# Two-layer trunk with latent attention, gated recurrence, pooling and squared-ReLU feed-forward

A Trainium2 kernel in Tile, and a series of changes to it. Each change is traced through the code, then its result is given.

Each of the two layers runs a mixer (a gated linear recurrence, windowed pooling and eight-head latent attention), a gated merge with an output projection, and a squared-ReLU feed-forward block, all added into the resident tile `x`. Most weights stream in through `chunk`, which loads a `raw` tile (three slots) and splits it into `whi` and `wlo` float32r tiles (two slots each); `dense` then adds the products hi·hi, hi·lo and lo·hi in PSUM. The PSUM tags are `acc` with three slots, `o` with one, `s` and `t` with two each; these eight one-bank tiles fill the eight banks per partition that the Trainium skill's page "PSUM — Partial Sum Buffer" gives. Short-lived SBUF values share the six-slot tag `tmp`, and many of the mixer's other values share the tags `z`, `e` and `v`. No semaphore is written by hand: data dependences, slot releases and the code order of first writes within each tag order the work.

## The inputs

The reference program's inputs, by name, type and shape:

~~~text
x: float32 [1, 512, 1024]
g_mix: float32 [2, 1024]
w_in: float32 [2, 1024, 4256]
w_pool_grp: float32 [2, 4, 64, 64]
pool_scale: float32 [2, 256]
w_pool_proj: float32 [2, 256, 1024]
g_q: float32 [2, 384]
w_q_up: float32 [2, 384, 768]
g_kv: float32 [2, 256]
w_kv_up: float32 [2, 256, 1024]
w_mla_o: float32 [2, 512, 1024]
conv_w: float32 [2, 4, 256]
conv_b: float32 [2, 256]
w_lru_a: float32 [2, 4, 64, 64]
b_lru_a: float32 [2, 256]
w_lru_x: float32 [2, 4, 64, 64]
b_lru_x: float32 [2, 256]
lru_lambda: float32 [2, 256]
w_lru_proj: float32 [2, 256, 1024]
b_gate: float32 [2, 3072]
w_out: float32 [2, 1024, 1024]
g_ffn: float32 [2, 1024]
w_ff1: float32 [2, 1024, 4096]
w_ff2: float32 [2, 4096, 1024]
g_final: float32 [1024]
~~~

## The kernel

This version passes the check below.

~~~python
from contextlib import ExitStack
import numpy as np
import concourse.bass as bass
import concourse.tile as tile
from concourse import mybir
from concourse._compat import with_exitstack
F32 = mybir.dt.float32
F32R = mybir.dt.float32r
AF = mybir.ActivationFunctionType
ALU = mybir.AluOpType
PSUM = bass.MemoryType.PSUM
P = 128
D = 1024
S = 512
L = 2
KB = D // P
NH = 8
NOPE = 64
ROPE = 32
DV = 64
QR = 384
KVR = 256
LRU = 256
POOL = 256
FF = 4096
EPS = 1e-6
ROPE_THETA = 10000.0
QK_SCALE = float((NOPE + ROPE) ** -0.5)
NEG = -1.0e30
HALVES = 2
FB = FF // P // HALVES
C_CKV, C_KR, C_QL, C_LRU, C_POOL = 0, 2, 3, 6, 8
C_K, C_V, C_SMALL, C_Q, C_MIX = 10, 11, 12, 13, 17
C_OUT = C_MIX + 4 * KB
C_FF = C_OUT + KB
FF_STEP = FB + 2 * KB
NCH = C_FF + HALVES * FF_STEP
V_GMIX, V_GQ, V_GKV, V_PSC, V_CW, V_CB = 0, 8, 11, 13, 15, 23
V_BA, V_BX, V_BG, V_LAM, V_GFF = 25, 27, 29, 53, 55
NV = 63
NVEC = L * NV + KB
K_CSE, K_CSO, K_MASK, K_ID, K_ONE, K_ROT, K_CNT, K_INV = 0, 512, 1024, 1536, 1664, 1792, 1920, 1952
NCONST = 1954
@with_exitstack
def trunk(ctx: ExitStack, tc, x_in, wts, vecs, consts, out):
    nc = tc.nc
    pool = lambda name, bufs=1, **kw: ctx.enter_context(tc.tile_pool(name=name, bufs=bufs, **kw))
    const = pool("const")
    xpool = pool("xpool")
    xsp = pool("xsp")
    wpool = pool("wpool")
    tmpp = pool("tmpp")
    ps = pool("ps", space=PSUM)
    def f(ap):
        return ap.bitcast(F32)
    cst = const.tile([P, NCONST], F32, name="cst")
    vec = const.tile([P, NVEC], F32, name="vec")
    x = xpool.tile([P, KB, S], F32, name="x")
    cse, cso = cst[:, K_CSE:K_CSE + S], cst[:, K_CSO:K_CSO + S]
    mask = cst[:, K_MASK:K_MASK + S]
    ident = cst[:, K_ID:K_ID + P]
    ones = const.tile([P, P], F32R, name="ones")
    rot = const.tile([P, P], F32R, name="rot")
    epst = const.tile([P, 1], F32, name="epst")
    hb = const.tile([P, L, 28], F32, name="hb")
    sp4 = const.tile([P, L, 2], F32, name="sp4")
    nsp4 = const.tile([P, L, 2], F32, name="nsp4")
    def vcol(l, c, n=1):
        return vec[:, l * NV + c:l * NV + c + n]
    def acc(name, tag="acc", bufs=3):
        return ps.tile([P, S], F32, tag=tag, bufs=bufs, name=name)
    def tmp(name, dt=F32):
        return tmpp.tile([P, S], dt, tag="tmp", bufs=6, name=name)
    def matmuls(dst, terms):
        n = len(terms)
        for i, (a, b) in enumerate(terms):
            nc.tensor.matmul(dst, lhsT=a, rhs=b, start=(i == 0), stop=(i == n - 1))
    def three(ah, al, bh, bl):
        return [(ah, bh), (ah, bl), (al, bh)]
    loaded = {}
    def load(l, c, cols=1024, off=0):
        raw = wpool.tile([P, 1024], F32, tag="raw", bufs=3, name=f"raw{l}_{c}")
        nc.sync.dma_start(raw[:, :cols], wts[l, c, :, off:off + cols])
        return raw
    def chunk(l, c, cols=1024, off=0):
        raw = loaded.pop((l, c), None)
        if raw is None:
            raw = load(l, c, cols, off)
        hi = wpool.tile([P, 1024], F32R, tag="whi", bufs=2, name=f"whi{l}_{c}")
        lo = wpool.tile([P, 1024], F32R, tag="wlo", bufs=2, name=f"wlo{l}_{c}")
        nc.scalar.copy(hi[:, :cols], raw[:, :cols])
        nc.vector.tensor_tensor(lo[:, :cols], raw[:, :cols], f(hi[:, :cols]), op=ALU.subtract)
        return hi, lo
    def blk(t, k):
        return t[:, k * P:(k + 1) * P]
    def dense(dst, w, acts, off=0):
        terms = []
        for k, (h, lo_) in enumerate(acts):
            terms += three(blk(w[0], off + k), blk(w[1], off + k), h, lo_)
        matmuls(dst, terms)
    def split(src, hi, lo, scale=None):
        if scale is None:
            nc.scalar.copy(hi, src)
            nc.vector.tensor_tensor(lo, src, f(hi), op=ALU.subtract)
        else:
            nc.scalar.activation(hi, src, AF.Copy, scale=scale)
            nc.vector.scalar_tensor_tensor(lo, src, scale, f(hi), op0=ALU.mult, op1=ALU.subtract)
    def sumsq(blocks, name):
        s = tmpp.tile([P, S], F32, tag="ssq", bufs=2, name=f"ssq{name}")
        for i, b in enumerate(blocks):
            if i == 0:
                nc.scalar.activation(s, b, AF.Square)
            else:
                q = tmp(f"sq{name}{i}")
                nc.scalar.activation(q, b, AF.Square)
                nc.gpsimd.tensor_tensor(s, s, q, op=ALU.add)
        return s
    def rsqrt_mean(s, n, dst, name):
        h, lo = tmp(f"nh{name}", F32R), tmp(f"nl{name}", F32R)
        split(s, h, lo)
        tot = acc(f"tot{name}", "o", 1)
        matmuls(tot, [(ones, h), (ones, lo)])
        y, t = tmp(f"ny{name}"), tmp(f"nt{name}")
        nc.scalar.activation(y, tot, AF.Abs_reciprocal_sqrt, bias=epst, scale=1.0 / n)
        nc.scalar.activation(t, y, AF.Square)
        nc.vector.scalar_tensor_tensor(t, tot, n * EPS, t, op0=ALU.add, op1=ALU.mult)
        nc.vector.tensor_scalar(t, t, -0.5 / n, 1.5, op0=ALU.mult, op1=ALU.add)
        nc.vector.tensor_tensor(dst, y, t, op=ALU.mult)
    def sumsq_x(name):
        return sumsq([x[:, k, :] for k in range(KB)], name)
    def norm_x(name, r, s):
        rsqrt_mean(s, D, r, name)
    def rstd_tile(name):
        return tmpp.tile([P, S], F32, tag="rstd", bufs=2, name=f"rstd{name}")
    def gained(l, col, name):
        res = []
        for k in range(KB):
            h = xsp.tile([P, S], F32R, tag="xh", bufs=KB, name=f"xh{name}{k}")
            lo = xsp.tile([P, S], F32R, tag="xl", bufs=KB, name=f"xl{name}{k}")
            split(x[:, k, :], h, lo, vcol(l, col + k))
            res.append((h, lo))
        return res
    def setup():
        nc.scalar.dma_start(vec, vecs)
        nc.sync.dma_start(x[:, 0, :], x_in[0])
        loaded[0, 0] = load(0, 0)
        for k in range(1, KB):
            nc.sync.dma_start(x[:, k, :], x_in[k])
        loaded[0, 1] = load(0, 1)
        nc.sync.dma_start(cst, consts)
        nc.vector.memset(epst, EPS)
        nc.vector.memset(f(ones), 1.0)
    def setup_late():
        nc.vector.tensor_copy(rot, cst[:, K_ROT:K_ROT + P])
    def setup_vectors():
        for l in range(L):
            nc.vector.tensor_scalar(hb[:, l, :], vcol(l, V_BA, 28), 0.5, None, op0=ALU.mult)
        lam = const.tile([P, L, 2], F32, name="lam")
        for l in range(L):
            nc.vector.tensor_copy(lam[:, l, :], vcol(l, V_LAM, 2))
        z = const.tile([P, L, 2], F32, name="z")
        r = const.tile([P, L, 2], F32, name="r")
        s2 = const.tile([P, L, 2], F32, name="s2")
        pl = const.tile([P, L, 2], F32, name="pl")
        nc.scalar.activation(z, lam, AF.Abs)
        nc.scalar.activation(z, z, AF.Exp, scale=-1.0)
        nc.vector.tensor_scalar(r, z, 2.0, None, op0=ALU.add)
        nc.vector.reciprocal(r, r)
        nc.vector.tensor_tensor(z, z, r, op=ALU.mult)
        nc.vector.tensor_tensor(s2, z, z, op=ALU.mult)
        nc.vector.tensor_scalar(pl, s2, 1.0 / 15.0, 1.0 / 13.0, op0=ALU.mult, op1=ALU.add)
        for d in (11.0, 9.0, 7.0, 5.0, 3.0, 1.0):
            nc.vector.tensor_tensor(pl, pl, s2, op=ALU.mult)
            nc.vector.tensor_scalar(pl, pl, 1.0 / d, None, op0=ALU.add)
        nc.vector.tensor_tensor(pl, pl, z, op=ALU.mult)
        nc.vector.tensor_scalar(lam, lam, -1.0, 0.0, op0=ALU.mult, op1=ALU.max)
        nc.vector.tensor_scalar(pl, pl, 8.0, None, op0=ALU.mult)
        nc.vector.scalar_tensor_tensor(sp4, lam, 4.0, pl, op0=ALU.mult, op1=ALU.add)
        nc.vector.tensor_scalar(nsp4, sp4, -1.0, None, op0=ALU.mult)
    def mixer(l, mix, rstd, ssq, xs):
        ot = [tuple(mix.tile([P, S], F32R, tag="ot", bufs=8, name=f"ot{l}_{p}{c}") for c in "hl") for p in range(4)]
        ly = [tuple(mix.tile([P, S], F32R, tag="ly", bufs=4, name=f"ly{l}_{b}{c}") for c in "hl") for b in range(2)]
        py = [tuple(mix.tile([P, S], F32R, tag="py", bufs=4, name=f"py{l}_{b}{c}") for c in "hl") for b in range(2)]
        with ExitStack() as st:
            at = st.enter_context(tc.tile_pool(name=f"at{l}", bufs=1))
            def project(c):
                a = acc(f"in{l}_{c}")
                dense(a, chunk(l, c), xs)
                return a
            def scaled(a, dst):
                nc.vector.tensor_tensor(dst, a, rstd, op=ALU.mult)
            def latent_in(a, tag, b):
                z = at.tile([P, S], F32, tag="z", bufs=7, name=f"z{tag}{l}_{b}")
                scaled(a, z)
                return z
            def latent_norm(zs, gcol, width, tag):
                n = len(zs)
                r = tmp(f"r{tag}{l}")
                rsqrt_mean(sumsq(zs, f"{tag}{l}"), width, r, f"{tag}{l}")
                res = []
                for b in range(n):
                    h = at.tile([P, S], F32R, tag=tag, bufs=2 * n, name=f"{tag}h{l}_{b}")
                    lo = at.tile([P, S], F32R, tag=tag, bufs=2 * n, name=f"{tag}l{l}_{b}")
                    nc.vector.tensor_tensor(zs[b], zs[b], r, op=ALU.mult)
                    split(zs[b], h, lo, vcol(l, gcol + b))
                    res.append((h, lo))
                return res
            a0, a1 = project(C_CKV), project(C_CKV + 1)
            norm_x(f"m{l}", rstd, ssq)
            if l == 0:
                setup_late()
                setup_vectors()
            zc = [latent_in(a0, "ckv", 0), latent_in(a1, "ckv", 1)]
            kra = project(C_KR)
            kr = tmp(f"kr{l}")
            scaled(kra, kr)
            zq = [latent_in(project(C_QL), "ql", 0)]
            ckv = latent_norm(zc, V_GKV, KVR, "ckv")
            nc.vector.tensor_tensor(kr, kr, cso, op=ALU.mult)
            krh, krl = tmp(f"krh{l}", F32R), tmp(f"krl{l}", F32R)
            split(kr, krh, krl)
            zq.append(latent_in(project(C_QL + 1), "ql", 1))
            kt = [tuple(at.tile([P, S], F32R, name=f"kt{l}_{e}{c}") for c in "hl") for e in range(2)]
            nope = [slice(0, 64), slice(64, 128)]
            rope = [slice(64, 128), slice(0, 64)]
            kra = acc(f"kra{l}", "o", 1)
            matmuls(kra, [(rot, krh), (rot, krl)])
            for e in range(2):
                r = rope[e]
                split(kra[r], kt[e][0][r], kt[e][1][r])
            zq.append(latent_in(project(C_QL + 2), "ql", 2))
            def lru_tile(name, dt=F32):
                return at.tile([P, S], dt, tag="v", bufs=8, name=name)
            def lru_in(b):
                z = at.tile([P, S + 8], F32, tag="e", bufs=5, name=f"lz{l}_{b}")
                nc.vector.memset(z[:, 0:8], 0.0)
                scaled(project(C_LRU + b), z[:, 8:])
                u = at.tile([P, S], F32, tag="z", bufs=7, name=f"lu{l}_{b}")
                cw = lambda j: vcol(l, V_CW + 2 * j + b)
                nc.vector.tensor_scalar(u, z[:, 8:8 + S], cw(3), vcol(l, V_CB + b), op0=ALU.mult, op1=ALU.add)
                for j in (2, 1, 0):
                    o = 8 - (3 - j)
                    nc.vector.scalar_tensor_tensor(u, z[:, o:o + S], cw(j), u, op0=ALU.mult, op1=ALU.add)
                return u
            def lru(b, u):
                uh, ul = tmp(f"uh{l}_{b}", F32R), tmp(f"ul{l}_{b}", F32R)
                split(u, uh, ul)
                ra, rx = acc(f"ra{l}_{b}", "s", 2), acc(f"rx{l}_{b}", "s", 2)
                dense(ra, small, [(uh, ul)], b)
                dense(rx, small, [(uh, ul)], 2 + b)
                tr, ti = lru_tile(f"tr{l}_{b}"), lru_tile(f"ti{l}_{b}")
                nc.scalar.activation(tr, ra, AF.Tanh, bias=hb[:, l, b:b + 1], scale=0.5)
                nc.scalar.activation(ti, rx, AF.Tanh, bias=hb[:, l, 2 + b:3 + b], scale=0.5)
                av, th = lru_tile(f"av{l}_{b}"), lru_tile(f"th{l}_{b}")
                sc, ns = sp4[:, l, b:b + 1], nsp4[:, l, b:b + 1]
                nc.scalar.activation(av, tr, AF.Exp, bias=ns, scale=ns)
                nc.scalar.activation(th, tr, AF.Tanh, bias=sc, scale=sc)
                nc.vector.tensor_scalar(tr, th, 1.0, None, op0=ALU.add)
                nc.vector.reciprocal(tr, tr)
                nc.vector.tensor_tensor(th, th, tr, op=ALU.mult)
                nc.scalar.activation(th, th, AF.Sqrt, scale=0.5)
                nc.vector.scalar_tensor_tensor(ti, ti, 1.0, u, op0=ALU.add, op1=ALU.mult)
                nc.vector.tensor_tensor(th, th, ti, op=ALU.mult)
                nc.vector.tensor_tensor_scan(u, av, th, 0.0, op0=ALU.mult, op1=ALU.add)
                split(u, *ly[b])
            def pool_in(b):
                z = at.tile([P, S + 8], F32, tag="e", bufs=5, name=f"pz{l}_{b}")
                nc.gpsimd.memset(z[:, 0:8], 0.0)
                scaled(project(C_POOL + b), z[:, 8:])
                wins = (1, 2) if b == 0 else (1, 2, 4, 8)
                cur = z
                for n, w in enumerate(wins):
                    part = slice(64, 128) if n == len(wins) - 1 else slice(0, 128)
                    nxt = at.tile([P, S + 8], F32, tag="e", bufs=5, name=f"win{l}_{b}{n}")
                    if n < len(wins) - 1:
                        nc.gpsimd.memset(nxt[:, 0:8], 0.0)
                    else:
                        nc.gpsimd.tensor_copy(nxt[0:64, 8:], cur[0:64, 8:])
                    nc.gpsimd.tensor_tensor(nxt[part, 8:], cur[part, 8:], cur[part, 8 - w:8 - w + S], op=ALU.add)
                    cur = nxt
                cnt = cst[:, K_CNT + 16 * b:K_CNT + 16 * b + 16]
                nc.gpsimd.tensor_tensor(cur[:, 8:24], cur[:, 8:24], cnt, op=ALU.mult)
                m = tmp(f"pm{l}_{b}")
                nc.vector.scalar_tensor_tensor(m, cur[:, 8:], cst[:, K_INV + b:K_INV + b + 1], z[:, 8:],
                                               op0=ALU.mult, op1=ALU.subtract)
                split(m, *py[b])
            def pool_out(b):
                w = chunk(l, C_SMALL, 128, 512 + b * P)
                a = acc(f"pa{l}_{b}", "o", 1)
                dense(a, w, [py[b]])
                split(a, *py[b], vcol(l, V_PSC + b))
            small = tuple(lru_tile(f"small{l}{c}", F32R) for c in "hl")
            split(load(l, C_SMALL, 512)[:, :512], *small)
            u0 = lru_in(0)
            qlat = latent_norm(zq, V_GQ, QR, "ql")
            u1 = lru_in(1)
            pool_in(0)
            lru(0, u0)
            pool_in(1)
            lru(1, u1)
            wv = chunk(l, C_V)
            v = []
            for t in range(4):
                a = acc(f"va{l}_{t}")
                terms = []
                for k in range(2):
                    h, lo = ckv[k]
                    terms += three(blk(h, t), blk(lo, t), wv[0][:, k * S:(k + 1) * S], wv[1][:, k * S:(k + 1) * S])
                matmuls(a, terms)
                vv = tuple(at.tile([P, S], F32R, tag="v", bufs=8, name=f"v{l}_{t}{c}") for c in "hl")
                split(a, *vv)
                v.append(vv)
            wk = chunk(l, C_K)
            pt = [at.tile([P, 13, P], F32R, name=f"pt{l}{c}") for c in "hl"]
            for c in range(2):
                nc.vector.memset(f(pt[c][:, 11, :]), 0.0)
            for h in range(NH):
                if h in (1, 2):
                    pool_out(h - 1)
                e, pr = h % 2, h // 2
                if e == 0:
                    wq = chunk(l, C_Q + pr, 768)
                    a = acc(f"ka{l}_{pr}")
                    dense(a, wk, ckv, 2 * pr)
                    for o in range(2):
                        r = nope[o]
                        split(a[r], kt[o][0][r], kt[o][1][r])
                a = acc(f"qa{l}_{h}")
                dense(a, wq, qlat, 3 * e)
                q = tmp(f"q{l}_{h}")
                nc.vector.tensor_tensor(q, a, cso if e else cse, op=ALU.mult)
                qh, ql = (at.tile([P, S], F32R, tag="z", bufs=7, name=f"qt{l}_{h}{c}") for c in "hl")
                split(q, qh, ql)
                kh, kl = kt[e]
                stat = at.tile([P, 8], F32, tag="stat", bufs=3, name=f"stat{l}_{h}")
                probs = []
                for i in range(4):
                    n, nn = (i + 1) * P, max((i + 1) * P, 256)
                    sc = ps.tile([P, S], F32, tag="s", bufs=2, name=f"s{l}_{h}{i}")
                    matmuls(sc[:, :nn], three(blk(qh, i), blk(ql, i), kh[:, :nn], kl[:, :nn]))
                    p = at.tile([P, S + 8], F32, tag="e", bufs=5, name=f"p{l}_{h}{i}")
                    nc.vector.tensor_tensor_reduce(
                        out=p[:, :n], in0=sc[:, :n], in1=mask[:, S - n:], op0=ALU.add, op1=ALU.min,
                        scale=-QK_SCALE, scalar=3.0e38, accum_out=stat[:, i:i + 1])
                    nc.scalar.activation(p[:, :n], p[:, :n], AF.Exp, bias=stat[:, i:i + 1], scale=-1.0,
                                         accum_out=stat[:, 4 + i:5 + i])
                    nc.vector.reciprocal(stat[:, 4 + i:5 + i], stat[:, 4 + i:5 + i])
                    nc.vector.tensor_scalar(p[:, :n], p[:, :n], stat[:, 4 + i:5 + i], None, op0=ALU.mult)
                    probs.append(p)
                for i in range(4):
                    n = i + 1
                    tp = ps.tile([P, 4, P], F32, tag="t", bufs=2, name=f"t{l}_{h}{i}")
                    for j in range(n):
                        nc.tensor.transpose(tp[:, j, :], blk(probs[i], j), ident)
                    dst = [pt[c][:, i:i + 3 * i + 1:3, :] for c in range(2)]
                    split(tp[:, :n, :], *dst)
                o = ps.tile([P, S], F32, tag="o", bufs=1, name=f"o{l}_{h}")
                cols = slice(pr * P, (pr + 1) * P)
                for j in range(4):
                    q0 = min(j, 2)
                    rh, rl = (pt[c][:, 3 * j + q0:3 * j + 4, :] for c in range(2))
                    for m, (aa, bb) in enumerate(three(v[j][0][:, cols], v[j][1][:, cols], rh, rl)):
                        nc.tensor.matmul(o[:, q0 * P:], lhsT=aa, rhs=bb, start=(j == 0 and m == 0), stop=(j == 3 and m == 2))
                r = nope[e]
                split(o[r], ot[pr][0][r], ot[pr][1][r])
        return py, ot, ly
    def merge(l, mg, rstd, xs, branches):
        res = []
        for j in range(KB):
            gates = []
            for b in range(3):
                a = acc(f"ga{l}_{j}{b}")
                dense(a, chunk(l, C_MIX + 4 * j + b), xs)
                g = tmp(f"g{l}_{j}{b}")
                nc.vector.tensor_tensor(g, a, rstd, op=ALU.mult)
                nc.scalar.activation(g, g, AF.Tanh, bias=hb[:, l, 4 + 8 * b + j:5 + 8 * b + j], scale=0.5)
                gates.append(g)
            w = chunk(l, C_MIX + 4 * j + 3)
            off = 0
            for b, br in enumerate(branches):
                a = acc(f"pj{l}_{j}{b}")
                dense(a, w, br, off)
                off += len(br)
                nc.vector.scalar_tensor_tensor(gates[b], gates[b], 1.0, a, op0=ALU.add, op1=ALU.mult)
            nc.gpsimd.tensor_tensor(gates[0], gates[0], gates[1], op=ALU.add)
            nc.gpsimd.tensor_tensor(gates[0], gates[0], gates[2], op=ALU.add)
            h = mg.tile([P, S], F32R, tag="mgh", bufs=KB, name=f"mgh{l}_{j}")
            lo = mg.tile([P, S], F32R, tag="mgl", bufs=KB, name=f"mgl{l}_{j}")
            split(gates[0], h, lo, 0.5)
            res.append((h, lo))
        return res
    def add_x(j, a):
        nc.vector.tensor_tensor(x[:, j, :], x[:, j, :], a, op=ALU.add)
    setup()
    for l in range(L):
        xs = gained(l, V_GMIX, f"m{l}")
        rstd, ssq = rstd_tile(f"m{l}"), sumsq_x(f"m{l}")
        with ExitStack() as st:
            mix = st.enter_context(tc.tile_pool(name=f"mix{l}", bufs=1))
            branches = mixer(l, mix, rstd, ssq, xs)
            with ExitStack() as st2:
                mg = st2.enter_context(tc.tile_pool(name=f"mg{l}", bufs=1))
                merged = merge(l, mg, rstd, xs, branches)
                for j in range(KB):
                    a = acc(f"wo{l}_{j}")
                    dense(a, chunk(l, C_OUT + j), merged)
                    add_x(j, a)
        xs = gained(l, V_GFF, f"f{l}")
        rstd, ssq = rstd_tile(f"f{l}"), sumsq_x(f"f{l}")
        with ExitStack() as st:
            ffp = st.enter_context(tc.tile_pool(name=f"ff{l}", bufs=1))
            for hf in range(HALVES):
                base = C_FF + hf * FF_STEP
                act = []
                first = acc(f"f1{l}_{hf}0")
                dense(first, chunk(l, base), xs)
                if hf == 0:
                    norm_x(f"f{l}", rstd, ssq)
                for m in range(FB):
                    a = first
                    if m:
                        a = acc(f"f1{l}_{hf}{m}")
                        dense(a, chunk(l, base + m), xs)
                    t = tmp(f"ft{l}_{hf}{m}")
                    nc.vector.scalar_tensor_tensor(t, a, 0.0, rstd, op0=ALU.max, op1=ALU.mult)
                    h = ffp.tile([P, S], F32R, tag="ah", bufs=FB + 2, name=f"ah{l}_{hf}{m}")
                    lo = ffp.tile([P, S], F32R, tag="al", bufs=FB + 2, name=f"al{l}_{hf}{m}")
                    nc.scalar.activation(h, t, AF.Square)
                    nc.gpsimd.tensor_tensor(t, t, t, op=ALU.mult)
                    nc.vector.tensor_tensor(lo, t, f(h), op=ALU.subtract)
                    act.append((h, lo))
                for j in range(KB):
                    a = acc(f"f2{l}_{hf}{j}")
                    w0 = chunk(l, base + FB + 2 * j)
                    w1 = chunk(l, base + FB + 2 * j + 1)
                    terms = []
                    for k in range(FB):
                        w, kk = (w0, k) if k < 8 else (w1, k - 8)
                        terms += three(blk(w[0], kk), blk(w[1], kk), *act[k])
                    matmuls(a, terms)
                    add_x(j, a)
    rstd = rstd_tile("fin")
    norm_x("fin", rstd, sumsq_x("fin"))
    for k in range(KB):
        y = tmp(f"y{k}")
        nc.vector.scalar_tensor_tensor(y, x[:, k, :], vec[:, L * NV + k:L * NV + k + 1], rstd, op0=ALU.mult, op1=ALU.mult)
        nc.sync.dma_start(out[k], y)
def _blocks(w):
    k, m = w.shape
    return w.reshape(k // P, P, m // P, P).transpose(2, 1, 0, 3).reshape(m // P, P, k)
def _pack_weights(a):
    f = np.float32
    wts = np.zeros((L, NCH, P, 1024), f)
    o_q = POOL
    o_kv = o_q + QR
    o_kr = o_kv + KVR
    o_lru = o_kr + ROPE
    o_g = o_lru + LRU
    half = ROPE // 2
    for l in range(L):
        w = a["w_in"][l]
        kr = w[:, o_kr:o_lru]
        ks = np.concatenate([kr[:, half:], kr[:, :half]], 1)
        wi = np.concatenate([w[:, o_kv:o_kr], kr, ks, kr, ks, w[:, o_q:o_kv], w[:, o_lru:o_g], w[:, :o_q]], 1)
        wts[l, :10] = _blocks(wi)
        kv = a["w_kv_up"][l].reshape(KVR, NH, NOPE + DV)
        wts[l, C_K] = _blocks(kv[:, :, :NOPE].reshape(KVR, NH * NOPE)).transpose(1, 0, 2).reshape(P, 1024)
        wts[l, C_V] = kv[:, :, NOPE:].reshape(2, P, NH * DV).transpose(1, 0, 2).reshape(P, 1024)
        sm = wts[l, C_SMALL]
        for n, name in enumerate(("w_lru_a", "w_lru_x", "w_pool_grp")):
            for g in range(4):
                c = (2 * n + g // 2) * P + (g % 2) * 64
                sm[(g % 2) * 64:(g % 2) * 64 + 64, c:c + 64] = a[name][l, g]
        wq = a["w_q_up"][l].reshape(QR, NH, NOPE + ROPE)
        for h in range(NH):
            n_, r_ = wq[:, h, :NOPE], wq[:, h, NOPE:]
            s_ = np.concatenate([r_[:, half:], r_[:, :half]], 1)
            b = _blocks(np.concatenate([r_, s_, n_] if h % 2 else [n_, r_, s_], 1))
            wts[l, C_Q + h // 2, :, (h % 2) * QR:(h % 2 + 1) * QR] = b[0]
        gb = _blocks(w[:, o_g:])
        pp, mo, lp = (_blocks(a[n][l]) for n in ("w_pool_proj", "w_mla_o", "w_lru_proj"))
        for j in range(KB):
            for b in range(3):
                wts[l, C_MIX + 4 * j + b] = gb[8 * b + j]
            wts[l, C_MIX + 4 * j + 3] = np.concatenate([pp[j], mo[j], lp[j]], 1)
        wts[l, C_OUT:C_OUT + KB] = _blocks(a["w_out"][l])
        f1 = _blocks(a["w_ff1"][l])
        f2 = _blocks(a["w_ff2"][l])
        for hf in range(HALVES):
            base = C_FF + hf * FF_STEP
            wts[l, base:base + FB] = f1[hf * FB:(hf + 1) * FB]
            part = f2[:, :, hf * FB * P:(hf + 1) * FB * P]
            for j in range(KB):
                wts[l, base + FB + 2 * j] = part[j, :, :1024]
                wts[l, base + FB + 2 * j + 1] = part[j, :, 1024:]
    return wts
def _pack_vectors(a):
    vec = np.zeros((P, NVEC), np.float32)
    def put(c, v):
        n = v.size // P
        vec[:, c:c + n] = v.reshape(n, P).T
    for l in range(L):
        o = l * NV
        for c, name in ((V_GMIX, "g_mix"), (V_GQ, "g_q"), (V_GKV, "g_kv"), (V_PSC, "pool_scale"), (V_CW, "conv_w"),
                        (V_CB, "conv_b"), (V_BA, "b_lru_a"), (V_BX, "b_lru_x"), (V_BG, "b_gate"),
                        (V_LAM, "lru_lambda"), (V_GFF, "g_ffn")):
            put(o + c, a[name][l])
    put(L * NV, a["g_final"])
    return vec
def _constants():
    f = np.float32
    c = np.zeros((P, NCONST), f)
    inv = np.power(f(ROPE_THETA), -np.arange(0, ROPE, 2, dtype=f) / f(ROPE)).astype(f)
    ang = (np.arange(S, dtype=f)[:, None] * inv[None, :]).astype(f).astype(np.float64)
    cos, sin = np.cos(ang).T, np.sin(ang).T
    cs = np.concatenate([cos, cos, -sin, sin], 0)
    c[:, K_CSE:K_CSE + S] = np.concatenate([np.ones((64, S)), cs], 0)
    c[:, K_CSO:K_CSO + S] = np.concatenate([cs, np.ones((64, S))], 0)
    q, k = np.arange(P)[:, None], np.arange(P)[None, :]
    c[:, K_MASK + S - P:K_MASK + S] = np.where(k <= q, 0.0, NEG)
    c[:, K_ID:K_ID + P] = np.eye(P)
    c[:, K_ONE:K_ONE + P] = 1.0
    c[:, K_ROT:K_ROT + P] = (q < 64) & (q % 32 == k % 32)
    win = np.repeat(np.array([[2, 4], [8, 16]]), 64, axis=1)
    for b in range(2):
        w = win[b][:, None]
        t = np.arange(16)[None, :]
        c[:, K_CNT + 16 * b:K_CNT + 16 * b + 16] = w / np.minimum(t + 1, w)
        c[:, K_INV + b] = 1.0 / win[b]
    return c
def kernel(**inputs):
    import concourse.bacc as bacc
    from concourse.bass_utils import run_bass_kernel_spmd
    a = {k: np.asarray(v) for k, v in inputs.items()}
    arrays = {
        "x_in": np.ascontiguousarray(a["x"][0].T).reshape(KB, P, S),
        "wts": _pack_weights(a),
        "vecs": _pack_vectors(a),
        "consts": _constants(),
    }
    nc = bacc.Bacc("TRN2", target_bir_lowering=False, num_devices=1, dynamic_dma_scratch_size=1024)
    args = [nc.dram_tensor(n, v.shape, F32, kind="ExternalInput").ap() for n, v in arrays.items()]
    args.append(nc.dram_tensor("out", (KB, P, S), F32, kind="ExternalOutput").ap())
    with tile.TileContext(nc) as tc:
        trunk(tc, *args)
    r = run_bass_kernel_spmd(nc, [arrays], core_ids=[0])
    o = r.results[0]["out"]
    return np.ascontiguousarray(o.reshape(D, S).T)[None]
~~~

## The check

Each version is built for the chip and then run in the instruction-level simulator with its race detector on. The run must end, and the outputs must be finite and agree with the reference within bounds. A version can fail by a data race (a PSUM bank conflict among them), a semaphore race, a deadlock, NaN or inf, wrong values, a read of memory that it has not written, or a refusal by the build. The simulator fills memory that was never written with NaN and refuses most reads of bytes that still belong to an earlier tile. Tile gives a tile its slot at its first write; tiles of one tag take their slots in the order in which the code first writes them, while other ready work may be reordered; a deadlock over slots is found when the kernel is built.

## Change 1, to the kernel above

This one passes the check and is taken as given; some later changes start from it.

~~~diff
--- before.py
+++ after.py
@@ -294,9 +294,9 @@
             u0 = lru_in(0)
             qlat = latent_norm(zq, V_GQ, QR, "ql")
             u1 = lru_in(1)
-            pool_in(0)
+            m0 = pool_in(0)
             lru(0, u0)
-            pool_in(1)
+            m1 = pool_in(1)
             lru(1, u1)
             wv = chunk(l, C_V)
             v = []
~~~

## Change 2, to the kernel above

~~~diff
--- before.py
+++ after.py
@@ -469,8 +469,9 @@
         sm = wts[l, C_SMALL]
         for n, name in enumerate(("w_lru_a", "w_lru_x", "w_pool_grp")):
             for g in range(4):
-                c = (2 * n + g // 2) * P + (g % 2) * 64
-                sm[(g % 2) * 64:(g % 2) * 64 + 64, c:c + 64] = a[name][l, g]
+                i = g // 2 + 4 if n == 2 else 2 * (g // 2) + n
+                r = (g % 2) * 64
+                sm[r:r + 64, i * P + r:i * P + r + 64] = a[name][l, g]
         wq = a["w_q_up"][l].reshape(QR, NH, NOPE + ROPE)
         for h in range(NH):
             n_, r_ = wq[:, h, :NOPE], wq[:, h, NOPE:]
@@ -541,7 +542,7 @@
     nc = bacc.Bacc("TRN2", target_bir_lowering=False, num_devices=1, dynamic_dma_scratch_size=1024)
     args = [nc.dram_tensor(n, v.shape, F32, kind="ExternalInput").ap() for n, v in arrays.items()]
     args.append(nc.dram_tensor("out", (KB, P, S), F32, kind="ExternalOutput").ap())
-    with tile.TileContext(nc) as tc:
+    with tile.TileContext(nc, schedule_with_timeline_sim=True) as tc:
         trunk(tc, *args)
     r = run_bass_kernel_spmd(nc, [arrays], core_ids=[0])
     o = r.results[0]["out"]
~~~

The change reorders the blocks of the `C_SMALL` chunk in `_pack_weights`, interleaving `w_lru_a` and `w_lru_x`, and passes `schedule_with_timeline_sim=True` to `TileContext`. Two things are to be checked: whether the order chosen under the new flag lets every tile obtain its slot, and whether the offsets `b` and `2 + b` in `lru` select the `w_lru_a` and `w_lru_x` blocks of group pair `b`.

`trunk` is unchanged, so every tag keeps its tiles, its `bufs` and its order of first writes. The flag chooses only among ready work, and the next tile of a tag can lose its free slot to no other tile. At `h = 1`, for example, `wk` and `wq` hold both `whi` slots when `pool_out(0)` asks for a third. The last reader of `wq`, `dense(a, wq, qlat, 3 * e)`, writes an `acc` tile, while `pool_out` takes `o`, so that matmul runs and frees the slot.

In the packing, `2 * (g // 2) + n` puts `w_lru_a` in blocks 0 and 2 and `w_lru_x` in blocks 1 and 3. `lru` still calls `dense(ra, small, [(uh, ul)], b)` and `dense(rx, small, [(uh, ul)], 2 + b)`. For `b = 0`, `rx` reads block 2, which is `w_lru_a` of groups 2 and 3. For `b = 1`, `ra` reads block 1, which is `w_lru_x` of groups 0 and 1.

All four gate blocks lie inside the 512 loaded columns, so nothing is refused. One gate of each pair uses the wrong matrix, and the recurrence is finite but wrong.

Verdict: it gives wrong values.

Result: the version gave wrong values.

~~~text
output 0 (1, 512, 1024): relative error 2.408e-01 (under 2e-2 is asked for); farthest at (0, 445, 136): 1.2232946157455444 for 3.190518379211426
~~~

## Change 3, on top of change 1

~~~diff
--- before.py
+++ after.py
@@ -78,14 +78,14 @@
     def three(ah, al, bh, bl):
         return [(ah, bh), (ah, bl), (al, bh)]
     loaded = {}
-    def load(l, c, cols=1024, off=0):
+    def load(l, c, cols=1024):
         raw = wpool.tile([P, 1024], F32, tag="raw", bufs=3, name=f"raw{l}_{c}")
-        nc.sync.dma_start(raw[:, :cols], wts[l, c, :, off:off + cols])
+        nc.sync.dma_start(raw[:, :cols], wts[l, c, :, :cols])
         return raw
-    def chunk(l, c, cols=1024, off=0):
+    def chunk(l, c, cols=1024):
         raw = loaded.pop((l, c), None)
         if raw is None:
-            raw = load(l, c, cols, off)
+            raw = load(l, c, cols)
         hi = wpool.tile([P, 1024], F32R, tag="whi", bufs=2, name=f"whi{l}_{c}")
         lo = wpool.tile([P, 1024], F32R, tag="wlo", bufs=2, name=f"wlo{l}_{c}")
         nc.scalar.copy(hi[:, :cols], raw[:, :cols])
@@ -229,8 +229,6 @@
                 r = rope[e]
                 split(kra[r], kt[e][0][r], kt[e][1][r])
             zq.append(latent_in(project(C_QL + 2), "ql", 2))
-            def lru_tile(name, dt=F32):
-                return at.tile([P, S], dt, tag="v", bufs=8, name=name)
             def lru_in(b):
                 z = at.tile([P, S + 8], F32, tag="e", bufs=5, name=f"lz{l}_{b}")
                 nc.vector.memset(z[:, 0:8], 0.0)
@@ -246,12 +244,12 @@
                 uh, ul = tmp(f"uh{l}_{b}", F32R), tmp(f"ul{l}_{b}", F32R)
                 split(u, uh, ul)
                 ra, rx = acc(f"ra{l}_{b}", "s", 2), acc(f"rx{l}_{b}", "s", 2)
-                dense(ra, small, [(uh, ul)], b)
-                dense(rx, small, [(uh, ul)], 2 + b)
-                tr, ti = lru_tile(f"tr{l}_{b}"), lru_tile(f"ti{l}_{b}")
+                dense(ra, small, [(uh, ul)], 2 + b)
+                dense(rx, small, [(uh, ul)], 4 + b)
+                tr, ti = tmp(f"tr{l}_{b}"), tmp(f"ti{l}_{b}")
                 nc.scalar.activation(tr, ra, AF.Tanh, bias=hb[:, l, b:b + 1], scale=0.5)
                 nc.scalar.activation(ti, rx, AF.Tanh, bias=hb[:, l, 2 + b:3 + b], scale=0.5)
-                av, th = lru_tile(f"av{l}_{b}"), lru_tile(f"th{l}_{b}")
+                av, th = tmp(f"av{l}_{b}"), tmp(f"th{l}_{b}")
                 sc, ns = sp4[:, l, b:b + 1], nsp4[:, l, b:b + 1]
                 nc.scalar.activation(av, tr, AF.Exp, bias=ns, scale=ns)
                 nc.scalar.activation(th, tr, AF.Tanh, bias=sc, scale=sc)
@@ -283,14 +281,14 @@
                 m = tmp(f"pm{l}_{b}")
                 nc.vector.scalar_tensor_tensor(m, cur[:, 8:], cst[:, K_INV + b:K_INV + b + 1], z[:, 8:],
                                                op0=ALU.mult, op1=ALU.subtract)
-                split(m, *py[b])
-            def pool_out(b):
-                w = chunk(l, C_SMALL, 128, 512 + b * P)
+                mh, ml = tmp(f"pmh{l}_{b}", F32R), tmp(f"pml{l}_{b}", F32R)
+                split(m, mh, ml)
+                return mh, ml
+            def pool_out(b, m):
                 a = acc(f"pa{l}_{b}", "o", 1)
-                dense(a, w, [py[b]])
+                dense(a, small, [m], b)
                 split(a, *py[b], vcol(l, V_PSC + b))
-            small = tuple(lru_tile(f"small{l}{c}", F32R) for c in "hl")
-            split(load(l, C_SMALL, 512)[:, :512], *small)
+            small = chunk(l, C_SMALL, 768)
             u0 = lru_in(0)
             qlat = latent_norm(zq, V_GQ, QR, "ql")
             u1 = lru_in(1)
@@ -316,7 +314,7 @@
                 nc.vector.memset(f(pt[c][:, 11, :]), 0.0)
             for h in range(NH):
                 if h in (1, 2):
-                    pool_out(h - 1)
+                    pool_out(h - 1, (m0, m1)[h - 1])
                 e, pr = h % 2, h // 2
                 if e == 0:
                     wq = chunk(l, C_Q + pr, 768)
@@ -467,7 +465,7 @@
         wts[l, C_K] = _blocks(kv[:, :, :NOPE].reshape(KVR, NH * NOPE)).transpose(1, 0, 2).reshape(P, 1024)
         wts[l, C_V] = kv[:, :, NOPE:].reshape(2, P, NH * DV).transpose(1, 0, 2).reshape(P, 1024)
         sm = wts[l, C_SMALL]
-        for n, name in enumerate(("w_lru_a", "w_lru_x", "w_pool_grp")):
+        for n, name in enumerate(("w_pool_grp", "w_lru_a", "w_lru_x")):
             for g in range(4):
                 c = (2 * n + g // 2) * P + (g % 2) * 64
                 sm[(g % 2) * 64:(g % 2) * 64 + 64, c:c + 64] = a[name][l, g]
~~~

The change loads `small` once through `chunk`, keeps it and the split pool means for `pool_out`, moves the `lru` temporaries to `tmp`, reorders the packing and removes `lru_tile`. Two things are to be checked: whether the six `tmp` slots suffice while `m0` and `m1` wait through `lru`, and whether the two `whi` and `wlo` slots can serve `small`, `wk` and `wq` until `pool_out(1, m1)`.

`pool_in` returns `mh, ml`, two `tmp` tiles whose last reader is `dense(a, small, [m], b)` in `pool_out`. In `lru(1, u1)`, `m0` and `m1` hold four of the six slots. `uh` and `ul` take two and, after the gate matmuls, leave them to `tr` and `ti`. `av` is then a seventh tile, and the lines that finish with `tr` and `ti` need `th`, which follows `av`. Only `pool_out` could free a pair, and `pool_out(0, m0)` comes first. Its `pa` tile follows head 0's `o` in the one-slot tag `o`, and head 0 needs its `q`, a `tmp` tile that follows `av`. The circle closes.

`small` holds one `whi` and one `wlo` slot until `pool_out(1, m1)` at `h = 2`. `wk` holds the others, and its later `ka` tiles follow head 0's `qa` in `acc`. `wq` at `h = 0` is third. Head 0's query needs `wq`, its `o` needs that query, and the `pa` that releases `small` follows that `o`. This is a second circle, standing beside the first, so no order exists.

Verdict: it deadlocks.

Result: the version deadlocked.

~~~text
DeadlockException: Deadlock detected!
Tile whi0_13_806 (needed by I-808, InstTensorCopy from kernel.py::91) is waiting for a slot of tag 'whi' of pool 'wpool' (bufs=2); all of that tag's slots are held by whi0_10_796, whi0_12_466.
Tile av0_1_731 (needed by I-733, InstActivation from kernel.py::254) is waiting for a slot of tag 'tmp' of pool 'tmpp' (bufs=6); all of that tag's slots are held by pmh0_0_629, pmh0_1_711, pml0_0_630, pml0_1_712, ti0_1_728, tr0_1_727.
Tile raw0_16_1407 (needed by I-1408, InstDMACopy from kernel.py::83) is waiting for a slot of tag 'raw' of pool 'wpool' (bufs=3); all of that tag's slots are held by raw0_13_804, raw0_14_1013, raw0_15_1210.
If the tiles on a line above must be live at the same time, raise bufs= for their tag or give some of them another tag.
  line 542, in kernel: with tile.TileContext(nc) as tc:
~~~

## Change 4, to the kernel above

~~~diff
--- before.py
+++ after.py
@@ -229,8 +229,6 @@
                 r = rope[e]
                 split(kra[r], kt[e][0][r], kt[e][1][r])
             zq.append(latent_in(project(C_QL + 2), "ql", 2))
-            def lru_tile(name, dt=F32):
-                return at.tile([P, S], dt, tag="v", bufs=8, name=name)
             def lru_in(b):
                 z = at.tile([P, S + 8], F32, tag="e", bufs=5, name=f"lz{l}_{b}")
                 nc.vector.memset(z[:, 0:8], 0.0)
@@ -241,17 +239,16 @@
                 for j in (2, 1, 0):
                     o = 8 - (3 - j)
                     nc.vector.scalar_tensor_tensor(u, z[:, o:o + S], cw(j), u, op0=ALU.mult, op1=ALU.add)
+                split(u, *ly[b])
                 return u
             def lru(b, u):
-                uh, ul = tmp(f"uh{l}_{b}", F32R), tmp(f"ul{l}_{b}", F32R)
-                split(u, uh, ul)
-                ra, rx = acc(f"ra{l}_{b}", "s", 2), acc(f"rx{l}_{b}", "s", 2)
-                dense(ra, small, [(uh, ul)], b)
-                dense(rx, small, [(uh, ul)], 2 + b)
-                tr, ti = lru_tile(f"tr{l}_{b}"), lru_tile(f"ti{l}_{b}")
-                nc.scalar.activation(tr, ra, AF.Tanh, bias=hb[:, l, b:b + 1], scale=0.5)
-                nc.scalar.activation(ti, rx, AF.Tanh, bias=hb[:, l, 2 + b:3 + b], scale=0.5)
-                av, th = lru_tile(f"av{l}_{b}"), lru_tile(f"th{l}_{b}")
+                w = chunk(l, C_SMALL, 256, 256 * b)
+                tr, ti = tmp(f"tr{l}_{b}"), tmp(f"ti{l}_{b}")
+                for g, t in enumerate((tr, ti)):
+                    a = acc(f"ra{l}_{b}{g}", "o", 1)
+                    dense(a, w, [ly[b]], g)
+                    nc.scalar.activation(t, a, AF.Tanh, bias=hb[:, l, 2 * g + b:2 * g + b + 1], scale=0.5)
+                av, th = tmp(f"av{l}_{b}"), tmp(f"th{l}_{b}")
                 sc, ns = sp4[:, l, b:b + 1], nsp4[:, l, b:b + 1]
                 nc.scalar.activation(av, tr, AF.Exp, bias=ns, scale=ns)
                 nc.scalar.activation(th, tr, AF.Tanh, bias=sc, scale=sc)
@@ -289,15 +286,11 @@
                 a = acc(f"pa{l}_{b}", "o", 1)
                 dense(a, w, [py[b]])
                 split(a, *py[b], vcol(l, V_PSC + b))
-            small = tuple(lru_tile(f"small{l}{c}", F32R) for c in "hl")
-            split(load(l, C_SMALL, 512)[:, :512], *small)
             u0 = lru_in(0)
             qlat = latent_norm(zq, V_GQ, QR, "ql")
             u1 = lru_in(1)
             pool_in(0)
-            lru(0, u0)
             pool_in(1)
-            lru(1, u1)
             wv = chunk(l, C_V)
             v = []
             for t in range(4):
@@ -317,6 +310,8 @@
             for h in range(NH):
                 if h in (1, 2):
                     pool_out(h - 1)
+                if h in (3, 5):
+                    lru((h - 3) // 2, (u0, u1)[(h - 3) // 2])
                 e, pr = h % 2, h // 2
                 if e == 0:
                     wq = chunk(l, C_Q + pr, 768)
@@ -469,8 +464,9 @@
         sm = wts[l, C_SMALL]
         for n, name in enumerate(("w_lru_a", "w_lru_x", "w_pool_grp")):
             for g in range(4):
-                c = (2 * n + g // 2) * P + (g % 2) * 64
-                sm[(g % 2) * 64:(g % 2) * 64 + 64, c:c + 64] = a[name][l, g]
+                i = g // 2 + 4 if n == 2 else 2 * (g // 2) + n
+                r = (g % 2) * 64
+                sm[r:r + 64, i * P + r:i * P + r + 64] = a[name][l, g]
         wq = a["w_q_up"][l].reshape(QR, NH, NOPE + ROPE)
         for h in range(NH):
             n_, r_ = wq[:, h, :NOPE], wq[:, h, NOPE:]
~~~

The change moves both `lru` calls into the head loop, splits `u` into `ly[b]` early, and gives each call its own `C_SMALL` chunk with repacked gate blocks. Two things are to be checked: whether the chunk in `lru` can get its `whi` and `wlo` slots beside `wk` and `wq`, and whether the gate matmuls read `ly[b]` before the closing `split(u, *ly[b])` overwrites it.

At `h = 3` the two `whi` slots belong to `wk`, which is read up to `h = 6`, and to the `wq` loaded at `h = 2`. The last reader of that `wq` is head 3's `dense(a, wq, qlat, 3 * e)`. It stands later in the code than `lru(0, u0)`, but it writes an `acc` tile, and the gate tiles take tag `o`, so no gate tile precedes it in `acc`. It runs ahead, `wq` releases its `whi` and `wlo` slots, and the `C_SMALL` chunk takes them. The first gate then needs head 2's `o` to be evacuated, the second needs the first gate's `Tanh`, and `tr`, `ti`, `av` and `th` fit in six `tmp` slots. `u0` and `u1` keep at most two of the seven `z` slots, which leaves five for the heads' query pairs. At `h = 5` the `wq` of `h = 4` and head 5's `qa` play these parts.

`lru_in` fills `ly[b]`, and `dense(a, w, [ly[b]], g)` reads it for `g` 0 and 1. The scan that rewrites `u` reads `av` and `th`, which come from `tr` and `ti`, so it follows both gate matmuls. The closing `split(u, *ly[b])` follows the scan.

The chunk at column `256 * b` holds blocks `2b` and `2b + 1`, the `w_lru_a` and `w_lru_x` of pair `b`.

Verdict: it passes the check.

Result: the version passed the check.

## Change 5, on top of change 1

~~~diff
--- before.py
+++ after.py
@@ -78,14 +78,14 @@
     def three(ah, al, bh, bl):
         return [(ah, bh), (ah, bl), (al, bh)]
     loaded = {}
-    def load(l, c, cols=1024, off=0):
+    def load(l, c, cols=1024):
         raw = wpool.tile([P, 1024], F32, tag="raw", bufs=3, name=f"raw{l}_{c}")
-        nc.sync.dma_start(raw[:, :cols], wts[l, c, :, off:off + cols])
+        nc.sync.dma_start(raw[:, :cols], wts[l, c, :, :cols])
         return raw
-    def chunk(l, c, cols=1024, off=0):
+    def chunk(l, c, cols=1024):
         raw = loaded.pop((l, c), None)
         if raw is None:
-            raw = load(l, c, cols, off)
+            raw = load(l, c, cols)
         hi = wpool.tile([P, 1024], F32R, tag="whi", bufs=2, name=f"whi{l}_{c}")
         lo = wpool.tile([P, 1024], F32R, tag="wlo", bufs=2, name=f"wlo{l}_{c}")
         nc.scalar.copy(hi[:, :cols], raw[:, :cols])
@@ -246,12 +246,12 @@
                 uh, ul = tmp(f"uh{l}_{b}", F32R), tmp(f"ul{l}_{b}", F32R)
                 split(u, uh, ul)
                 ra, rx = acc(f"ra{l}_{b}", "s", 2), acc(f"rx{l}_{b}", "s", 2)
-                dense(ra, small, [(uh, ul)], b)
-                dense(rx, small, [(uh, ul)], 2 + b)
-                tr, ti = lru_tile(f"tr{l}_{b}"), lru_tile(f"ti{l}_{b}")
+                dense(ra, small, [(uh, ul)], 2 + b)
+                dense(rx, small, [(uh, ul)], 4 + b)
+                tr, ti = tmp(f"tr{l}_{b}"), tmp(f"ti{l}_{b}")
                 nc.scalar.activation(tr, ra, AF.Tanh, bias=hb[:, l, b:b + 1], scale=0.5)
                 nc.scalar.activation(ti, rx, AF.Tanh, bias=hb[:, l, 2 + b:3 + b], scale=0.5)
-                av, th = lru_tile(f"av{l}_{b}"), lru_tile(f"th{l}_{b}")
+                av, th = tmp(f"av{l}_{b}"), tmp(f"th{l}_{b}")
                 sc, ns = sp4[:, l, b:b + 1], nsp4[:, l, b:b + 1]
                 nc.scalar.activation(av, tr, AF.Exp, bias=ns, scale=ns)
                 nc.scalar.activation(th, tr, AF.Tanh, bias=sc, scale=sc)
@@ -283,14 +283,14 @@
                 m = tmp(f"pm{l}_{b}")
                 nc.vector.scalar_tensor_tensor(m, cur[:, 8:], cst[:, K_INV + b:K_INV + b + 1], z[:, 8:],
                                                op0=ALU.mult, op1=ALU.subtract)
-                split(m, *py[b])
-            def pool_out(b):
-                w = chunk(l, C_SMALL, 128, 512 + b * P)
+                mh, ml = tmp(f"pmh{l}_{b}", F32R), tmp(f"pml{l}_{b}", F32R)
+                split(m, mh, ml)
+                return mh, ml
+            def pool_out(b, m):
                 a = acc(f"pa{l}_{b}", "o", 1)
-                dense(a, w, [py[b]])
+                dense(a, small, [m], b)
                 split(a, *py[b], vcol(l, V_PSC + b))
-            small = tuple(lru_tile(f"small{l}{c}", F32R) for c in "hl")
-            split(load(l, C_SMALL, 512)[:, :512], *small)
+            small = chunk(l, C_SMALL, 768)
             u0 = lru_in(0)
             qlat = latent_norm(zq, V_GQ, QR, "ql")
             u1 = lru_in(1)
@@ -316,7 +316,7 @@
                 nc.vector.memset(f(pt[c][:, 11, :]), 0.0)
             for h in range(NH):
                 if h in (1, 2):
-                    pool_out(h - 1)
+                    pool_out(h - 1, (m0, m1)[h - 1])
                 e, pr = h % 2, h // 2
                 if e == 0:
                     wq = chunk(l, C_Q + pr, 768)
@@ -467,7 +467,7 @@
         wts[l, C_K] = _blocks(kv[:, :, :NOPE].reshape(KVR, NH * NOPE)).transpose(1, 0, 2).reshape(P, 1024)
         wts[l, C_V] = kv[:, :, NOPE:].reshape(2, P, NH * DV).transpose(1, 0, 2).reshape(P, 1024)
         sm = wts[l, C_SMALL]
-        for n, name in enumerate(("w_lru_a", "w_lru_x", "w_pool_grp")):
+        for n, name in enumerate(("w_pool_grp", "w_lru_a", "w_lru_x")):
             for g in range(4):
                 c = (2 * n + g // 2) * P + (g % 2) * 64
                 sm[(g % 2) * 64:(g % 2) * 64 + 64, c:c + 64] = a[name][l, g]
~~~

The change loads `small` once with `chunk`, has `pool_in` return split means in `tmp` tiles for `pool_out`, moves `tr`, `ti`, `av` and `th` to `tmp`, and reorders the packing. Two things are to be checked: whether `wq` can get `whi` and `wlo` slots while `small` and `wk` are live, and whether `lru(1, u1)` can get its `tmp` slots while `m0` and `m1` are held.

`small = chunk(l, C_SMALL, 768)` takes one of two `whi` slots, and its last reader is `dense(a, small, [m], b)` in `pool_out(1, m1)` at `h = 2`. `wk` takes the other. At `h = 0`, `wq` asks for a third. Head 0's `qa` reads `wq`, and head 0's `o` needs that query. The `pa` tiles share the one-slot tag `o` and are first written after head 0's `o`, so `small` stays held. The `ka` tiles that would finish `wk` follow head 0's `qa` in `acc`, so `wk` stays held too. `wq` waits for a slot that only work behind `wq` can free; `wlo` is in the same state.

In `tmp`, the two pairs `mh, ml` hold four of six slots until `pool_out`. In `lru(1, u1)`, `tr` and `ti` hold the last two after `uh` and `ul` end, and both stay live past the write of `th`, which follows `av`. `av` therefore waits for `pool_out(0, m0)`, whose `pa` waits for head 0's `o`, whose `q` is a `tmp` tile behind `av`. Both circles are closed, and the build cannot order the kernel.

Verdict: it deadlocks.

Result: the version deadlocked.

~~~text
DeadlockException: Deadlock detected!
Tile whi0_13_806 (needed by I-808, InstTensorCopy from kernel.py::91) is waiting for a slot of tag 'whi' of pool 'wpool' (bufs=2); all of that tag's slots are held by whi0_10_796, whi0_12_466.
Tile av0_1_731 (needed by I-733, InstActivation from kernel.py::256) is waiting for a slot of tag 'tmp' of pool 'tmpp' (bufs=6); all of that tag's slots are held by pmh0_0_629, pmh0_1_711, pml0_0_630, pml0_1_712, ti0_1_728, tr0_1_727.
Tile raw0_16_1407 (needed by I-1408, InstDMACopy from kernel.py::83) is waiting for a slot of tag 'raw' of pool 'wpool' (bufs=3); all of that tag's slots are held by raw0_13_804, raw0_14_1013, raw0_15_1210.
If the tiles on a line above must be live at the same time, raise bufs= for their tag or give some of them another tag.
  line 544, in kernel: with tile.TileContext(nc) as tc:
~~~

## Change 6, on top of change 4

~~~diff
--- before.py
+++ after.py
@@ -245,7 +245,7 @@
                 w = chunk(l, C_SMALL, 256, 256 * b)
                 tr, ti = tmp(f"tr{l}_{b}"), tmp(f"ti{l}_{b}")
                 for g, t in enumerate((tr, ti)):
-                    a = acc(f"ra{l}_{b}{g}", "o", 1)
+                    a = acc(f"ra{l}_{b}{g}")
                     dense(a, w, [ly[b]], g)
                     nc.scalar.activation(t, a, AF.Tanh, bias=hb[:, l, 2 * g + b:2 * g + b + 1], scale=0.5)
                 av, th = tmp(f"av{l}_{b}"), tmp(f"th{l}_{b}")
~~~

The change takes the PSUM tile of each gate in `lru` from the three-slot tag `acc` instead of the one-slot tag `o`. Two things are to be checked: whether the `C_SMALL` chunk in `lru` can get `whi` and `wlo` slots without waiting for a `qa` matmul whose `acc` tile follows the gate tiles, and whether each gate tile is read by its `Tanh` before its slot is reused.

At `h = 3` the two `whi` slots are held by `wk`, which is read again at `h = 4` and `h = 6`, and by the `wq` loaded at `h = 2`. The last reader of that `wq` is head 3's `dense(a, wq, qlat, 3 * e)`. From `h = 2` on, the code first writes the `acc` tiles in this order: `ka`, head 2's `qa`, the two gate tiles of `lru(0, u0)`, head 3's `qa`.

The chunk in `lru` waits for `wq` to release a `whi` slot. `wq` waits for head 3's `qa`, whose `acc` tile cannot be written before both gate tiles. The gate matmuls wait for the chunk. A free slot in `acc` does not help, because the order within the tag is fixed, and `wk`'s later `ka` tiles stand further back in it. The `raw` tiles of this chunk, the next `wq` and the second `lru` chunk then fill all three `raw` slots, so loading stops as well.

For the gate tiles themselves, `nc.scalar.activation(t, a, AF.Tanh` is an accessor of `a`, and a slot is released only after every accessor. That place holds, but the matmul before it never starts.

Verdict: it deadlocks.

Result: the version deadlocked.

~~~text
DeadlockException: Deadlock detected!
Tile whi0_12_1070 (needed by I-1072, InstTensorCopy from kernel.py::91) is waiting for a slot of tag 'whi' of pool 'wpool' (bufs=2); all of that tag's slots are held by whi0_10_732, whi0_14_963.
Tile raw0_16_1417 (needed by I-1418, InstDMACopy from kernel.py::83) is waiting for a slot of tag 'raw' of pool 'wpool' (bufs=3); all of that tag's slots are held by raw0_12_1068, raw0_12_1296, raw0_15_1189.
If the tiles on a line above must be live at the same time, raise bufs= for their tag or give some of them another tag.
  line 540, in kernel: with tile.TileContext(nc) as tc:
~~~
